# A change to a kernel

A Trainium2 kernel in Tile. Each change is traced through the code before it is run; then its result is given, and at the end why.

## The inputs

From the reference program:

~~~python
D_MODEL = 1024
BATCH = 1
SEQ = 256
DEPTH = 2
DEC_BATCH = 8
DEC_SEQ = 4
PAST_LEN = 2048
PAGE_SIZE = 128
POOL_WINDOWS = (2, 4, 8, 16)
N_POOL_GROUPS = 4
POOL_GROUP_DIM = D_MODEL // 8
POOL_DIM = N_POOL_GROUPS * POOL_GROUP_DIM
POOL_BUF = 15
SSM_INNER = D_MODEL
SSM_HEAD_DIM = 64
SSM_HEADS = SSM_INNER // SSM_HEAD_DIM
SSM_GROUPS = 4
SSM_HEADS_PER_GROUP = SSM_HEADS // SSM_GROUPS
SSM_STATE = 128
CONV_WIDTH = 4
CONV_DIM = SSM_INNER + 2 * SSM_GROUPS * SSM_STATE
SSD_CHUNK = 128
N_MEM = 256
MEM_HEADS = 4
MEM_HEAD_DIM = D_MODEL // 8
MEM_DIM = MEM_HEADS * MEM_HEAD_DIM
N_BRANCH = 3
D_FF = 2816
EPS = 1e-6
IN_SPLITS = (POOL_DIM, SSM_INNER, CONV_DIM, SSM_HEADS, MEM_DIM, N_BRANCH * D_MODEL)
IN_COLS = 7184
F32 = jnp.float32
kernel_name = 'hybrid_pool_ssd_memxattn_macaron_step'
~~~

The reference program's inputs, by name, type and shape:

~~~text
x_prompt: float32 [1, 256, 1024]
x_sample: float32 [8, 4, 1024]
mem_prompt: float32 [1, 256, 1024]
state_pool: float32 [2, 8, 15, 512]
state_conv: float32 [2, 8, 3, 2048]
state_ssm: float32 [2, 8, 16, 64, 128]
cache_mem_k: float32 [2, 8, 256, 4, 128]
cache_mem_v: float32 [2, 8, 256, 4, 128]
ffn1_norm: float32 [2, 1024]
ffn1_w_gate: float32 [2, 1024, 2816]
ffn1_w_up: float32 [2, 1024, 2816]
ffn1_w_down: float32 [2, 2816, 1024]
mix_norm: float32 [2, 1024]
w_in: float32 [2, 1024, 7184]
gate_bias: float32 [2, 3072]
pool_w: float32 [2, 4, 128, 128]
pool_scale: float32 [2, 512]
conv_w: float32 [2, 4, 2048]
conv_b: float32 [2, 2048]
dt_bias: float32 [2, 16]
a_log: float32 [2, 16]
d_skip: float32 [2, 16]
ssm_norm: float32 [2, 1024]
mem_norm: float32 [2, 1024]
w_mem_k: float32 [2, 1024, 512]
w_mem_v: float32 [2, 1024, 512]
w_br_pool: float32 [2, 512, 1024]
w_br_ssm: float32 [2, 1024, 1024]
w_br_mem: float32 [2, 512, 1024]
w_o: float32 [2, 1024, 1024]
ffn2_norm: float32 [2, 1024]
ffn2_w_gate: float32 [2, 1024, 2816]
ffn2_w_up: float32 [2, 1024, 2816]
ffn2_w_down: float32 [2, 2816, 1024]
final_norm: float32 [1024]
~~~

## The kernel

This version passes the check below.

~~~python
from contextlib import ExitStack
import concourse.bass as bass
import concourse.tile as tile
from concourse import mybir
from concourse._compat import with_exitstack
F32 = mybir.dt.float32
F32R = mybir.dt.float32r
AF = mybir.ActivationFunctionType
ALU = mybir.AluOpType
AX = mybir.AxisListType
PSUM = bass.MemoryType.PSUM
L, D, P = 2, 1024, 128
KC = D // P
TP, TS, T = 256, 32, 288
DB, DL = 8, 4
DFF = 2816
FC = DFF // P
NM = 256
EPS = 1e-6
SLAB = 8
N_TILES = L * (2 * 3 * FC * KC + 56 * KC + 2 * 4 * KC + (4 + 8 + 4) * KC + KC * KC)
N_SLABS = N_TILES // SLAB
C_POOL, C_Z, C_XBC, C_DT, C_Q, C_G = 0, 512, 1536, 3584, 3600, 4112
V_F1, V_MIX, V_F2, V_MEM, V_SSM, V_PS, V_GB, V_CW, V_CB, V_DS, V_DT, V_AL = (
    0, 8, 16, 24, 32, 40, 44, 68, 132, 148, 156, 172)
V_N = 188
V_FIN = L * V_N
V_TOT = V_FIN + 8
K_ID, K_M3, K_SL, K_SM, K_SS, K_BM, K_SEL, K_IC = 0, 128, 512, 640, 672, 704, 712, 728
K_TOT = K_IC + 64
H = 16
POOL_W = (2, 4, 8, 16)
UC = 15 + TP + DB * (15 + DL)
CC = 3 + TP + DB * (3 + DL)
def group_order(tiles, cuts):
    for a, b in zip((0,) + cuts[:-1], cuts):
        for t in tiles:
            for k in range(a, b):
                yield t, k
FIRST = (KC - 2, KC)
def ffn_groups(which):
    g, u, d = (f"ffn{which}_w_{x}" for x in ("gate", "up", "down"))
    yield "up", (0, 1), [(g, 0), (u, 0), (g, P), (u, P)], FIRST
    for c in range(2, FC):
        yield "up", (c,), [(g, c * P), (u, c * P)], (KC,)
    cuts = tuple(range(4, FC, 4)) + (FC,)
    for m in range(0, KC, 2):
        yield "down", (m, m + 1), [(d, m * P), (d, m * P + P)], cuts
def mixer_groups():
    def w(kind, c, base, n=KC):
        return kind, (c,), [("w_in", base + c * P)], (n,)
    order = list(range(8, 16)) + list(range(8))
    yield "xbc", tuple(order[:4]), [("w_in", C_XBC + c * P) for c in order[:4]], FIRST
    for c in order[4:]:
        yield w("xbc", c, C_XBC)
    for c in range(8):
        yield w("z", c, C_Z)
    for c in range(4):
        yield w("u", c, C_POOL)
    for c in range(4):
        yield w("q", c, C_Q)
    for c in range(10):
        if c < 8:
            yield w("g0", c, C_G)
        if c >= 2:
            yield "b0", (c - 2,), [("w_br_pool", (c - 2) * P)], (4,)
    for c in range(10):
        if c < 8:
            yield w("g1", c, C_G + D)
        if c >= 2:
            yield "b1", (c - 2,), [("w_br_ssm", (c - 2) * P)], (KC,)
    for c in range(10):
        if c < 8:
            yield w("g2", c, C_G + 2 * D)
        if c >= 2:
            yield "b2", (c - 2,), [("w_br_mem", (c - 2) * P)], (4,)
    yield "o", (0, 1, 2, 3), [("w_o", c * P) for c in range(4)], FIRST
    for c in range(4, 8):
        yield "o", (c,), [("w_o", c * P)], (KC,)
def weight_plan():
    plan = []
    for i in range(L):
        for h in range(4):
            plan += [("w_mem_k", i, k * P, h * P) for k in range(KC)]
        for k in range(KC):
            plan += [("w_mem_v", i, k * P, c * P) for c in range(4)]
    for i in range(L):
        for groups in (ffn_groups(1), mixer_groups(), ffn_groups(2)):
            for _, _, tiles, cuts in groups:
                plan += [(n, i, k * P, c) for (n, c), k in group_order(tiles, cuts)]
    assert len(plan) == N_TILES
    return plan
class Stream:
    def __init__(self, nc, raw_pool, split_pool, wpack):
        self.nc, self.raw_pool, self.split_pool, self.wpack = nc, raw_pool, split_pool, wpack
        self.pos = 0
        self.loaded, self.split_ = {}, {}
        self.n_loaded = self.n_split = 0
        self.work = []
        self.pool_share = 0
    def load_to(self, n):
        while self.n_loaded <= min(n, N_SLABS - 1):
            raw = self.raw_pool.tile([P, SLAB * P], F32, tag="raw", name="raw")
            self.nc.sync.dma_start(out=raw, in_=self.wpack[self.n_loaded])
            self.loaded[self.n_loaded] = raw
            self.n_loaded += 1
    def split_to(self, n):
        nc = self.nc
        while self.n_split <= min(n, N_SLABS - 1):
            raw = self.loaded.pop(self.n_split)
            hi = self.split_pool.tile([P, SLAB * P], F32R, tag="whi", name="whi")
            lo = self.split_pool.tile([P, SLAB * P], F32R, tag="wlo", name="wlo")
            nc.scalar.activation(out=hi, in_=raw, func=AF.Copy)
            eng = nc.gpsimd if self.pool_share and self.n_split % self.pool_share == 0 else nc.vector
            eng.tensor_tensor(out=lo, in0=raw, in1=hi.bitcast(F32), op=ALU.subtract)
            self.split_[self.n_split] = (hi, lo)
            self.n_split += 1
    def take(self, n=1):
        s, j = divmod(self.pos, SLAB)
        if j == 0:
            self.split_.pop(s - 1, None)
            self.tick(s)
        assert j + n <= SLAB
        self.pos += n
        hi, lo = self.split_[s]
        return hi[:, j * P:(j + n) * P], lo[:, j * P:(j + n) * P]
    def tick(self, s):
        self.split_to(s + 2)
        self.load_to(s + 5)
        self.step()
    def step(self):
        for item in list(self.work):
            if item[0] > 0:
                item[0] -= 1
            elif next(item[1], item) is item:
                self.work.remove(item)
    def start(self, gen, delay=0):
        item = [delay, gen]
        self.work.append(item)
        return item
    def finish(self, items=None):
        for item in list(self.work if items is None else items):
            if item in self.work:
                LATE.append((self.pos, item[1].__name__, item[0]))
                for _ in item[1]:
                    pass
                self.work.remove(item)
LATE = []
@with_exitstack
def trunk_kernel(ctx, tc, wpack, xT, memT, vecs, consts, wdt, wpool, hpool, hconv, h0T, kT, vC,
                 o_y, o_pool, o_conv, o_ssm_p, o_ssm_s, o_mk, o_mv):
    nc = tc.nc
    V, A, G, PE = nc.vector, nc.scalar, nc.gpsimd, nc.tensor
    cp = ctx.enter_context(tc.tile_pool(name="cp", bufs=1))
    rawp = ctx.enter_context(tc.tile_pool(name="rawp", bufs=4))
    splp = ctx.enter_context(tc.tile_pool(name="splp", bufs=3))
    up = ctx.enter_context(tc.tile_pool(name="up", bufs=30))
    k4 = ctx.enter_context(tc.tile_pool(name="k4", bufs=5))
    tp = ctx.enter_context(tc.tile_pool(name="tp", bufs=12))
    t2 = ctx.enter_context(tc.tile_pool(name="t2", bufs=4))
    sp = ctx.enter_context(tc.tile_pool(name="sp", bufs=1))
    rp = ctx.enter_context(tc.tile_pool(name="rp", bufs=2))
    pp_ = ctx.enter_context(tc.tile_pool(name="pp", bufs=8, space=PSUM))
    ctx.enter_context(tc.manual_schedule())
    def unit(name, dt=F32):
        return up.tile([P, 2, T], dt, tag="u", name=name)
    def tmp(name, cols=T, parts=P, dt=F32):
        return tp.tile([P, 384], dt, tag="t", name=name)[:parts, :cols]
    def wide(name, parts=P, cols=512, dt=F32):
        return t2.tile([P, 512], dt, tag="t2", name=name)[:parts, :cols]
    def bank(name):
        return pp_.tile([P, 512], F32, tag="b", name=name)
    def tt(out, a, b, op, eng=None):
        (eng or V).tensor_tensor(out=out, in0=a, in1=b, op=op)
    def ts(out, a, s1, op0, s2=None, op1=None):
        if op1 is None:
            V.tensor_scalar(out=out, in0=a, scalar1=s1, scalar2=None, op0=op0)
        else:
            V.tensor_scalar(out=out, in0=a, scalar1=s1, scalar2=s2, op0=op0, op1=op1)
    def stt(out, a, s, b, op0, op1):
        V.scalar_tensor_tensor(out=out, in0=a, scalar=s, in1=b, op0=op0, op1=op1)
    def mm(out, lhsT, rhs, start=True, stop=True):
        PE.matmul(out, lhsT=lhsT, rhs=rhs, start=start, stop=stop)
    def act(out, a, func, **kw):
        A.activation(out=out, in_=a, func=func, **kw)
    W = Stream(nc, rawp, splp, wpack)
    vec = cp.tile([P, V_TOT], F32, name="vec")
    con = cp.tile([P, K_TOT], F32, name="con")
    ident = con[:, K_ID:K_ID + P]
    tri = con[:, K_M3:K_M3 + P]
    ones = con[:, K_M3 + P:K_M3 + 2 * P]
    slt = con[:, K_SL:K_SL + P]
    smk = con[:TS, K_SM:K_SM + TS]
    sst = con[:TS, K_SS:K_SS + TS]
    x = cp.tile([P, KC, T], F32, name="x")
    def col(i, off, c):
        k = i * V_N + off + c
        return vec[:, k:k + 1]
    def hi_of(hi, src, scale=None):
        if scale is None:
            act(hi, src, AF.Copy)
        else:
            act(hi, src, AF.Copy, scale=scale)
    def lo_of(lo, src, hi, scale=None):
        if scale is None:
            tt(lo, src, hi.bitcast(F32), ALU.subtract)
        else:
            stt(lo, src, scale, hi.bitcast(F32), ALU.mult, ALU.subtract)
    def mm3(out, w, xh, xl, first, last):
        mm(out, w[0], xh, first, False)
        mm(out, w[0], xl, False, False)
        mm(out, w[1], xh, False, last)
    def chunk(units, c):
        return units[c // 2][:, c % 2, :]
    def products(tiles, cuts, xs):
        ps = [bank("ps") for _ in tiles]
        for j, k in group_order(range(len(tiles)), cuts):
            mm3(ps[j][:, :T], W.take(), chunk(xs[0], k), chunk(xs[1], k), k == 0, k == cuts[-1] - 1)
        return ps
    def square(acc, src, first):
        if first:
            tt(acc, src, src, ALU.mult, G)
        else:
            sq = tmp("sqr", src.shape[-1])
            tt(sq, src, src, ALU.mult, G)
            tt(acc, acc, sq, ALU.add, G)
    def rstd_cols(accs, starts, width, name):
        n = len(accs) * len(starts)
        ps = bank("ps_" + name)
        for a, acc in enumerate(accs):
            for j, s in enumerate(starts):
                k = a * len(starts) + j
                mm(ps[:, k:k + 1], acc[:, s:s + P], ones[:, 0:1])
        v = sp.tile([P, 12], F32, tag="rs_v", name="rs_v", bufs=2)[:, :n]
        ts(v, ps[:, :n], 1.0 / width, ALU.mult, EPS, ALU.add)
        r = sp.tile([P, 12], F32, tag="rs_r", name="rs_r", bufs=2)[:, :n]
        act(r, v, AF.Sqrt)
        V.reciprocal(out=r, in_=r)
        t = sp.tile([P, 12], F32, tag="rs_t", name="rs_t", bufs=2)[:, :n]
        tt(t, r, r, ALU.mult)
        tt(t, t, v, ALU.mult)
        ts(t, t, -0.5, ALU.mult, 1.5, ALU.add)
        tt(r, r, t, ALU.mult)
        return r
    TOK = (0, P, T - P)
    def spread(r):
        ps = bank("ps_spread")
        mm(ps[:, 0:P], r[:, 0:1].to_broadcast([P, P]), ident)
        mm(ps[:, P:TP], r[:, 1:2].to_broadcast([P, P]), ident)
        mm(ps[:, TP:T], r[:, 2:3].to_broadcast([P, P]), ident[:, P - TS:P])
        return ps
    class Norm:
        def __init__(self, name, gain):
            self.xh = [unit(f"{name}h{j}", F32R) for j in range(KC // 2)]
            self.xl = [unit(f"{name}l{j}", F32R) for j in range(KC // 2)]
            self.acc = rp.tile([P, T], F32, tag="acc", name="acc", bufs=1)
            self.R = rp.tile([P, T], F32, tag="R", name="R_" + name)
            self.gain = gain
        def add(self, c):
            hi_of(chunk(self.xh, c), x[:, c, :], self.gain(c))
            square(self.acc, x[:, c, :], c == 0)
        def add_lo(self, c):
            lo_of(chunk(self.xl, c), x[:, c, :], chunk(self.xh, c), self.gain(c))
        def finish(self):
            r = rstd_cols([self.acc], TOK, D, "norm")
            yield
            ps = spread(r)
            act(self.R, ps[:, :T], AF.Copy)
            yield
        def xs(self):
            return self.xh, self.xl
    def x_update(cs, pss, norm, scale=None):
        for c, ps in zip(cs, pss):
            if scale is None:
                tt(x[:, c, :], ps[:, :T], x[:, c, :], ALU.add)
            else:
                stt(x[:, c, :], ps[:, :T], scale, x[:, c, :], ALU.mult, ALU.add)
            if norm:
                norm.add(c)
        if norm:
            for c in cs:
                norm.add_lo(c)
        if norm and cs[-1] == KC - 1:
            yield
            yield from norm.finish()
    mem = [unit(f"mem{j}") for j in range(KC // 2)]
    nc.sync.dma_start(out=vec, in_=vecs)
    for j in range(KC // 2):
        nc.sync.dma_start(out=mem[j][:, :, :NM], in_=memT[:, 2 * j:2 * j + 2, :])
    W.load_to(1)
    nc.sync.dma_start(out=con, in_=consts)
    W.load_to(4)
    nc.sync.dma_start(out=x, in_=xT)
    Rm = cp.tile([P, NM], F32, name="Rm")
    rv = cp.tile([P, 2], F32, name="rv")
    sel2 = cp.tile([48, H], F32R, name="sel2")
    macc = tmp("macc", NM)
    mhl = []
    def mem_split(i, cs):
        if i == len(mhl):
            mhl.append(([unit(f"memh{j}", F32R) for j in range(KC // 2)],
                        [unit(f"meml{j}", F32R) for j in range(KC // 2)]))
        mh, ml = mhl[i]
        for c in cs:
            s = chunk(mem, c)[:, :NM]
            hi_of(chunk(mh, c)[:, :NM], s, col(i, V_MEM, c))
            lo_of(chunk(ml, c)[:, :NM], s, chunk(mh, c)[:, :NM], col(i, V_MEM, c))
    def mem_norm():
        for c in range(KC):
            square(macc, chunk(mem, c)[:, :NM], c == 0)
        yield
        yield
        r = rstd_cols([macc], (0, P), D, "mem")
        V.tensor_copy(out=rv, in_=r)
        yield
        ps = bank("ps_rm")
        for j in range(2):
            mm(ps[:, j * P:(j + 1) * P], rv[:, j:j + 1].to_broadcast([P, P]), ident)
        act(Rm, ps[:, :NM], AF.Copy)
        act(sel2, con[:48, K_SEL:K_SEL + H], AF.Copy)
    def first_norm(norm):
        for c in range(KC):
            norm.add(c)
            norm.add_lo(c)
            if c % 2:
                yield
        yield from norm.finish()
    def mem_out(i, kps, h, ksb):
        yield
        tt(ksb[:, h, :], kps[:, :NM], Rm, ALU.mult)
        if h == 3:
            yield
            nc.sync.dma_start(out=o_mk[i], in_=ksb)
    def mem_out_v(i, pss, vsb):
        for m in range(2):
            ts(vsb[:, m, :], pss[m], rv[:, m:m + 1], ALU.mult)
        yield
        nc.sync.dma_start(out=o_mv[i], in_=vsb)
    mem_split(0, range(KC))
    W.split_to(1)
    mn = W.start(mem_norm())
    n0 = Norm("n0", lambda c: col(0, V_F1, c))
    for i in range(L):
        mh, ml = mhl[i]
        ksb = k4.tile([P, 4, NM], F32, tag="k4", name="ksb")
        for h in range(4):
            ps = bank("ps_k")
            for k in range(KC):
                mm3(ps[:, :NM], W.take(), chunk(mh, k)[:, :NM], chunk(ml, k)[:, :NM], k == 0, k == KC - 1)
            W.start(mem_out(i, ps, h, ksb), 2 if i == 0 and h < 2 else 0)
        if i == 0:
            W.finish([mn])
            W.start(first_norm(n0))
        vsb = k4.tile([P, 2, 512], F32, tag="k4", name="vsb")
        pss = [bank("ps_v0"), bank("ps_v1")]
        for k in range(KC):
            wh, wl = W.take(4)
            if i == 0 and k % 2 == 0:
                mem_split(1, (k, k + 1))
            for m in range(2):
                s = slice(m * P, (m + 1) * P)
                mm(pss[m], chunk(mh, k)[:, s], wh, k == 0, False)
                mm(pss[m], chunk(mh, k)[:, s], wl, False, False)
                mm(pss[m], chunk(ml, k)[:, s], wh, False, k == KC - 1)
        W.start(mem_out_v(i, pss, vsb))
    def ffn(i, which, cur, nxt):
        hh, hl = [], []
        def evac(c, pg, pu):
            g, h = tmp("fg"), tmp("fh")
            tt(g, pg[:, :T], cur.R, ALU.mult)
            act(g, g, AF.Silu)
            tt(h, pu[:, :T], cur.R, ALU.mult)
            yield
            tt(h, h, g, ALU.mult)
            hi_of(chunk(hh, c), h)
            yield
            lo_of(chunk(hl, c), h, chunk(hh, c))
        ups = []
        norm = None
        for kind, cs, tiles, cuts in ffn_groups(which):
            if kind == "up":
                ps = products(tiles, cuts, cur.xs())
                for j, c in enumerate(cs):
                    if c % 2 == 0:
                        hh.append(unit("hidh", F32R))
                        hl.append(unit("hidl", F32R))
                    ups.append(W.start(evac(c, ps[2 * j], ps[2 * j + 1])))
            else:
                ps = [bank("pd") for _ in tiles]
                for j, k in group_order(range(2), cuts):
                    w = W.take()
                    if k == FC - 2:
                        W.finish(ups)
                    mm3(ps[j][:, :T], w, chunk(hh, k), chunk(hl, k), k == 0, k == FC - 1)
                if nxt and norm is None:
                    norm = Norm(*nxt)
                last = W.start(x_update(cs, ps, norm, 0.5))
        if not nxt:
            W.finish([last])
        return norm
    def mixer(i, cur, nxt):
        hc = sp.tile([P, 16, DB, 3], F32, tag="hc", name="hc")
        nc.sync.dma_start(out=hc, in_=hconv[i])
        co = sp.tile([P, 16, 27], F32, tag="co", name="co")
        wd = sp.tile([P, KC, 16], F32, tag="wd", name="wd")
        nc.sync.dma_start(out=wd, in_=wdt[i])
        wdh = sp.tile([P, KC, 16], F32R, tag="wdh", name="wdh")
        wdl = sp.tile([P, KC, 16], F32R, tag="wdl", name="wdl")
        hi_of(wdh, wd)
        lo_of(wdl, wd, wdh)
        wp_ = sp.tile([P, 4, P], F32, tag="wp", name="wp")
        nc.sync.dma_start(out=wp_, in_=wpool[i])
        hp = sp.tile([P, 4, DB, 15], F32, tag="hp", name="hp")
        nc.sync.dma_start(out=hp, in_=hpool[i])
        def seg(ap):
            return ap.rearrange("p (b t) -> p b t", b=DB)
        xh, xl = cur.xs()
        bc = [unit(f"bc{j}") for j in range(4)]
        xsu = [unit(f"xs{j}") for j in range(4)]
        zu, ub, qu = [], [], []
        def conv(c, ps):
            buf, a = tmp("cbuf", CC), tmp("cacc", CC)
            bs = seg(buf[:, 3 + TP:CC])
            G.memset(buf[:, 0:3], 0.0)
            G.tensor_copy(out=bs[:, :, 0:3], in_=hc[:, c])
            tt(buf[:, 3:3 + TP], ps[:, :TP], cur.R[:, :TP], ALU.mult)
            tt(bs[:, :, 3:7], seg(ps[:, TP:T]), seg(cur.R[:, TP:T]), ALU.mult)
            G.tensor_copy(out=co[:, c, 0:3], in_=buf[:, TP:TP + 3])
            G.tensor_copy(out=seg(co[:, c, 3:27]), in_=bs[:, :, 4:7])
            n = CC - 3
            ts(a[:, :n], buf[:, :n], col(i, V_CW, c), ALU.mult)
            for k in range(1, 4):
                stt(a[:, :n], buf[:, k:k + n], col(i, V_CW, 16 * k + c), a[:, :n], ALU.mult, ALU.add)
            yield
            dst = chunk(xsu, c) if c < 8 else chunk(bc, c - 8)
            act(dst[:, :TP], a[:, :TP], AF.Silu, bias=col(i, V_CB, c))
            act(seg(dst[:, TP:T]), seg(a[:, 3 + TP:CC])[:, :, 0:4], AF.Silu, bias=col(i, V_CB, c))
            if c == 7:
                nc.sync.dma_start(out=o_conv[i], in_=co)
        nst = sp.tile([48, TP], F32R, tag="nst", name="nst")
        nac = sp.tile([H, T], F32, tag="nac", name="nac")
        nact = sp.tile([P, 3, H], F32, tag="nact", name="nact")
        dtt = sp.tile([P, 3, H], F32, tag="dtt", name="dtt")
        wt = sp.tile([P, 3, H], F32, tag="wt", name="wt")
        b01 = sp.tile([P, H], F32, tag="b01", name="b01")
        Ms = sp.tile([TS, H, TS], F32, tag="Ms", name="Ms")
        Eb = sp.tile([P, 8, TS], F32, tag="Eb", name="Eb")
        Ee = sp.tile([P, DB, H], F32, tag="Ee", name="Ee")
        cbm = sp.tile([P, 4, 384], F32, tag="cbm", name="cbm")
        Bt = sp.tile([P, 2, 512], F32, tag="Bt", name="Bt")
        Bst = sp.tile([96, 512], F32R, tag="Bst", name="Bst")
        yoff = sp.tile([P, 8, TS], F32, tag="yoff", name="yoff")
        xss, xst = [], []
        CH = ((0, P), (P, P), (TP, TS))
        def B_(g):
            return chunk(bc, g)
        def C_(g):
            return chunk(bc, 4 + g)
        def dt_work(ps_dt):
            dtr = tmp("dtr", T, H)
            tt(dtr, ps_dt[:H, :T], cur.R[:H], ALU.mult)
            S = [P, 3, H]
            v, e, s, q2, p_, la = (sp.tile(S, F32, tag=f"dt{k}", name=f"dt{k}") for k in range(6))
            G.memset(v[:, 2, :], 0.0)
            G.memset(nst.bitcast(F32), 0.0)
            yield
            pt = bank("ps_dtt")
            for j, (a, n) in enumerate(CH):
                PE.transpose(pt[:n, j * H:(j + 1) * H], dtr[:, a:a + n], ident[:H, :H])
            bias = vec[:, i * V_N + V_DT:i * V_N + V_DT + H]
            tt(v[:, 0:2], pt[:, :2 * H].rearrange("p (a h) -> p a h", a=2),
               bias.unsqueeze(1).to_broadcast([P, 2, H]), ALU.add)
            tt(v[:TS, 2, :], pt[:TS, 2 * H:3 * H], bias[:TS], ALU.add)
            stt(e, v, -1.0, v, ALU.mult, ALU.min)
            act(e, e, AF.Exp)
            ea = sp.tile([P, H], F32, tag="ea", name="ea")
            act(ea, vec[:, i * V_N + V_AL:i * V_N + V_AL + H], AF.Exp)
            yield
            ts(s, e, 2.0, ALU.add)
            V.reciprocal(out=s, in_=s)
            tt(s, s, e, ALU.mult)
            tt(q2, s, s, ALU.mult)
            ts(p_, q2, 1.0 / 15.0, ALU.mult)
            for k in (13, 11, 9, 7, 5, 3):
                stt(p_, p_, 1.0 / k, q2, ALU.add, ALU.mult)
            stt(p_, p_, 1.0, s, ALU.add, ALU.mult)
            ts(v, v, 0.0, ALU.max)
            stt(dtt, p_, 2.0, v, ALU.mult, ALU.add)
            tt(la, dtt, ea.unsqueeze(1).to_broadcast(S), ALU.mult)
            yield
            ph = bank("ps_nac")
            mm(ph[:H, 0:P], la[:, 0, :], tri)
            mm(ph[:H, P:TP], la[:, 1, :], tri)
            mm(ph[:H, TP:T], la[:TS, 2, :], smk)
            pw = bank("ps_suf")
            mm(pw[:, 0:H], slt, la[:, 0, :])
            mm(pw[:, H:2 * H], slt, la[:, 1, :])
            mm(pw[:TS, 2 * H:3 * H], sst, la[:TS, 2, :])
            mm(pw[:, 3 * H:4 * H], slt, la[:, 0, :], True, False)
            mm(pw[:, 3 * H:4 * H], ones, la[:, 1, :], False, True)
            act(nst[0:H, :], ph[:H, :TP], AF.Copy)
            V.tensor_copy(out=nac, in_=ph[:H, :T])
            tt(nst[32:32 + H, :], nac[:, :TP], nst[0:H, :].bitcast(F32), ALU.subtract)
            act(wt[:, 0, :], pw[:, 3 * H:4 * H], AF.Exp, scale=-1.0)
            act(wt[:, 1, :], pw[:, H:2 * H], AF.Exp, scale=-1.0)
            act(wt[:TS, 2, :], pw[:TS, 2 * H:3 * H], AF.Exp, scale=-1.0)
            ts(b01, pw[:, 0:H], -1.0, ALU.mult)
            ex = tmp("dex", TS, H)
            act(ex, nac[:, TP:T], AF.Exp, scale=-1.0)
            bd = tmp("dbd", P, H)
            rb = wide("rbd", H)
            tt(rb.rearrange("p (h t) -> p h t", h=H), nac[:, TP:T].unsqueeze(1).to_broadcast([H, H, TS]),
               ident[:H, :H].unsqueeze(2).to_broadcast([H, H, TS]), ALU.mult)
            tt(bd.rearrange("p (b h) -> p b h", b=DB), seg(ex)[:, :, 3:4].to_broadcast([H, DB, H]),
               ident[:H, :H].unsqueeze(1).to_broadcast([H, DB, H]), ALU.mult)
            yield
            pt = bank("ps_nact")
            for j, (a, n) in enumerate(CH):
                PE.transpose(pt[:n, j * H:(j + 1) * H], nac[:, a:a + n], ident[:H, :H])
            pe = bank("ps_eb")
            for h in range(H):
                mm(pe[64 * (h % 2):64 * (h % 2) + 64, (h // 2) * TS:(h // 2 + 1) * TS],
                   ident[:H, h:h + 1].to_broadcast([H, 64]), ex)
            mm(pe[:, 256:384], ones[:H, :], bd)
            pr = bank("ps_rb")
            mm(pr[:TS, :], ones[:H, :TS], rb)
            V.tensor_copy(out=nact[:, 0:2].rearrange("p a h -> p (a h)"), in_=pt[:, :2 * H])
            V.tensor_copy(out=nact[:TS, 2], in_=pt[:TS, 2 * H:3 * H])
            yield
            V.tensor_copy(out=Eb.rearrange("p a t -> p (a t)"), in_=pe[:, :256])
            V.tensor_copy(out=Ee.rearrange("p b h -> p (b h)"), in_=pe[:, 256:384])
            tt(Ms, nact[:TS, 2, :].unsqueeze(2).to_broadcast([TS, H, TS]),
               pr[:TS, :].rearrange("p (h t) -> p h t", h=H), ALU.subtract)
            ts(Ms, Ms, 0.0, ALU.min)
            act(Ms, Ms, AF.Exp)
        def cb_work():
            def products_of(gs):
                out = []
                for g in gs:
                    ps = bank("ps_cb")
                    mm(ps[:, 0:TP], B_(g)[:, 0:P], C_(g)[:, 0:TP])
                    mm(ps[:, TP:384], B_(g)[:, P:TP], C_(g)[:, P:TP])
                    out.append((g, ps))
                return out
            def masked(todo):
                for g, ps in todo:
                    tt(cbm[:, g, :], ps[:, :384], con[:, K_M3:K_M3 + 384], ALU.mult)
            def turned(j):
                a, n = CH[j]
                pb = bank("ps_bt")
                for g in range(4):
                    PE.transpose(pb[:n, g * P:(g + 1) * P], B_(g)[:, a:a + n], ident)
                return pb
            todo = products_of((0, 1))
            yield
            masked(todo)
            todo = products_of((2, 3))
            yield
            masked(todo)
            ps = bank("ps_cbs")
            for g in range(4):
                mm(ps[:TS, g * TS:(g + 1) * TS], B_(g)[:, TP:T], C_(g)[:, TP:T])
            pb = turned(2)
            yield
            act(Bst[0:TS], pb[:TS], AF.Copy)
            act(Bst[TS:2 * TS], pb[:TS], AF.Copy)
            tt(Bst[2 * TS:], pb[:TS], Bst[0:TS].bitcast(F32), ALU.subtract)
            cs = tmp("cbs", 4 * TS, TS)
            cs3 = cs.rearrange("p (g t) -> p g t", g=4)
            tt(cs3, ps[:TS, :4 * TS].rearrange("p (g t) -> p g t", g=4),
               smk.unsqueeze(1).to_broadcast([TS, 4, TS]), ALU.mult)
            M4 = Ms.rearrange("p (g h) t -> p g h t", g=4)
            tt(M4, M4, cs3.unsqueeze(2).to_broadcast([TS, 4, 4, TS]), ALU.mult)
            pb = [turned(0), turned(1)]
            yield
            for j in range(2):
                act(Bt[:, j, :], pb[j], AF.Copy)
        def xss_work():
            px = [bank("ps_xs0"), bank("ps_xs1")]
            for p in range(8):
                PE.transpose(px[p // 4][:TS, (p % 4) * P:(p % 4 + 1) * P], chunk(xsu, p)[:, TP:T], ident)
            yield
            xw = [wide("xsw", TS) for q in range(2)]
            for q in range(2):
                xss.append(unit(f"xss{q}").rearrange("p a t -> p (a t)")[:TS, :512])
                xst.append(unit(f"xst{q}", F32R).rearrange("p a t -> p (a t)")[:96, :512])
                xs3 = xss[q].rearrange("p (h d) -> p h d", h=8)
                tt(xs3, px[q][:TS, :].rearrange("p (h d) -> p h d", h=8),
                   dtt[:TS, 2, 8 * q:8 * q + 8].unsqueeze(2).to_broadcast([TS, 8, 64]), ALU.mult)
                tt(xw[q].rearrange("p (h d) -> p h d", h=8), xs3,
                   wt[:TS, 2, 8 * q:8 * q + 8].unsqueeze(2).to_broadcast([TS, 8, 64]), ALU.mult, G)
            yield
            for q in range(2):
                act(xst[q][0:TS], xw[q], AF.Copy)
                act(xst[q][2 * TS:], xw[q], AF.Copy)
                tt(xst[q][TS:2 * TS], xw[q], xst[q][0:TS].bitcast(F32), ALU.subtract)
        def sample_state(b):
            hb = k4.tile([P, D], F32, tag="k4", name="hb")
            nc.sync.dma_start(out=hb, in_=h0T[i, b])
            yield
            bm = wide("bm", 96, 512, F32R)
            ts(bm, Bst.bitcast(F32), con[:96, K_BM + b:K_BM + b + 1], ALU.mult)
            yield
            s = slice(DL * b, DL * b + DL)
            py = bank("ps_yo")
            for p in range(8):
                mm(py[:, p * DL:(p + 1) * DL], hb[:, p * P:(p + 1) * P], C_(p // 2)[:, TP + DL * b:TP + DL * b + DL])
            h3 = hb.rearrange("p (h d) -> p h d", h=H)
            tt(h3, h3, Ee[:, b, :].unsqueeze(2).to_broadcast([P, H, 64]), ALU.mult, G)
            pu = [bank("ps_up0"), bank("ps_up1")]
            for g in range(4):
                mm(pu[g // 2][:, (g % 2) * 256:(g % 2 + 1) * 256], bm[:, g * P:(g + 1) * P],
                   xst[g // 2][:, (g % 2) * 256:(g % 2 + 1) * 256])
            yield
            tt(yoff[:, :, s], py[:, :32].rearrange("p (a t) -> p a t", a=8), Eb[:, :, s], ALU.mult)
            for q in range(2):
                tt(hb[:, q * 512:(q + 1) * 512], hb[:, q * 512:(q + 1) * 512], pu[q], ALU.add)
            yield
            nc.sync.dma_start(out=o_ssm_s[i, b], in_=hb)
        def pair(p):
            g = p // 2
            px, prow = bank("ps_x"), bank("ps_row")
            for j in range(2):
                PE.transpose(px[:, j * P:(j + 1) * P], chunk(xsu, p)[:, j * P:(j + 1) * P], ident)
            for j in range(2):
                mm(prow[:, j * TP:(j + 1) * TP], sel2[:, 2 * p + j:2 * p + j + 1].to_broadcast([48, P]), nst)
            yield
            xd, xw = tmp("xd", TP), tmp("xw", TP)
            xd4 = xd.rearrange("p (t h d) -> p t h d", t=2, h=2)
            E = [tmp("E0", 384), tmp("E1", 384)]
            for j in range(2):
                h = 2 * p + j
                pr = prow[:, j * TP:(j + 1) * TP]
                for t_ in range(2):
                    ts(E[j][:, TP * t_:TP * t_ + P], pr[:, t_ * P:(t_ + 1) * P], nact[:, t_, h:h + 1], ALU.subtract,
                       0.0, ALU.max)
                act(E[j][:, P:TP], pr[:, P:TP], AF.Exp, scale=-1.0, bias=b01[:, h:h + 1])
                ed = E[j].rearrange("p (a t) -> p a t", a=3)[:, 0:3:2, :]
                act(ed, ed, AF.Exp, scale=-1.0)
            hs = slice(2 * p, 2 * p + 2)
            tt(xd4, px[:, :TP].rearrange("p (t h d) -> p t h d", t=2, h=2),
               dtt[:, 0:2, hs].unsqueeze(3).to_broadcast([P, 2, 2, 64]), ALU.mult)
            tt(xw.rearrange("p (t h d) -> p t h d", t=2, h=2), xd4,
               wt[:, 0:2, hs].unsqueeze(3).to_broadcast([P, 2, 2, 64]), ALU.mult, G)
            yield
            for j in range(2):
                tt(E[j], E[j], cbm[:, g, :], ALU.mult)
            yield
            py = bank("ps_y")
            for j in range(2):
                h = 2 * p + j
                o = py[64 * j:64 * j + 64]
                a, b = xd[:, 64 * j:64 * j + 64], xd[:, P + 64 * j:P + 64 * j + 64]
                mm(o[:, 0:P], a, E[j][:, 0:P])
                mm(o[:, P:TP], a, E[j][:, P:TP], True, False)
                mm(o[:, P:TP], b, E[j][:, TP:384], False, True)
                mm(o[:, TP:T], xss[h // 8][:, (h % 8) * 64:(h % 8 + 1) * 64], Ms[:, h, :])
            mm(py[:, 320:448], xw[:, 0:P], Bt[:, 0, g * P:(g + 1) * P], True, False)
            mm(py[:, 320:448], xw[:, P:TP], Bt[:, 1, g * P:(g + 1) * P], False, True)
            yield
            yc, st = tmp("yc"), tmp("st", P)
            stt(yc, chunk(xsu, p), col(i, V_DS, p), py[:, :T], ALU.mult, ALU.add)
            act(st, py[:, 320:448], AF.Copy)
            tt(yc[:, TP:T], yc[:, TP:T], yoff[:, p, :], ALU.add)
            tt(chunk(zu, p), chunk(zu, p), yc, ALU.mult)
            yield
            nc.sync.dma_start(out=o_ssm_p[i, p], in_=st)
        ysh, ysl = [], []
        gacc = [None] * 4
        def squares(g):
            gacc[g] = tmp("gacc")
            for j in range(2):
                square(gacc[g], zu[g][:, j, :], j == 0)
            yield
        def group_norm():
            r = rstd_cols(gacc, TOK, D // 4, "gn")
            yield
            ps = [spread(r[:, 3 * g:3 * g + 3]) for g in range(2)]
            yield
            for half in range(2):
                nx = []
                for j in range(2):
                    g = 2 * half + j
                    Rg = tmp("Rg")
                    act(Rg, ps[j][:, :T], AF.Copy)
                    tt(zu[g], zu[g], Rg.unsqueeze(1).to_broadcast([P, 2, T]), ALU.mult)
                    if half == 0:
                        nx.append(spread(r[:, 3 * g + 6:3 * g + 9]))
                    ysh.append(unit(f"ysh{g}", F32R))
                    ysl.append(unit(f"ysl{g}", F32R))
                    for c in range(2):
                        hi_of(ysh[g][:, c, :], zu[g][:, c, :], col(i, V_SSM, 2 * g + c))
                yield
                ps = nx
                for g in (2 * half, 2 * half + 1):
                    for c in range(2):
                        lo_of(ysl[g][:, c, :], zu[g][:, c, :], ysh[g][:, c, :], col(i, V_SSM, 2 * g + c))
        yph, ypl = [], []
        po = sp.tile([P, 4, DB + 1, 15], F32, tag="po", name="po")
        def pool_mix(g, ps):
            u = ub[g]
            us = seg(u[:, 15 + TP:UC])
            w = POOL_W[g]
            tt(u[:, 15:15 + TP], ps[:, :TP], cur.R[:, :TP], ALU.mult)
            tt(us[:, :, 15:19], seg(ps[:, TP:T]), seg(cur.R[:, TP:T]), ALU.mult)
            at, lo, step = u, 0, 1
            while step < w:
                nx = wide("pw", P, UC)
                tt(nx[:, lo + step:UC], at[:, lo + step:UC], at[:, lo:UC - step], ALU.add, G)
                at, lo, step = nx, lo + step, step * 2
            G.tensor_copy(out=po[:, g, 0, :], in_=u[:, TP:TP + 15])
            G.tensor_copy(out=po[:, g, 1:, :], in_=us[:, :, 4:19])
            yield
            if g == 3:
                yield
                nc.sync.dma_start(out=o_pool[i], in_=po)
            d = tmp("pd")
            stt(d[:, :TP], at[:, 15:15 + TP], 1.0 / w, u[:, 15:15 + TP], ALU.mult, ALU.subtract)
            stt(seg(d[:, TP:T]), seg(at[:, 15 + TP:UC])[:, :, 15:19], 1.0 / w, us[:, :, 15:19], ALU.mult, ALU.subtract)
            f = tmp("pf", 16)
            tt(f[:, :w - 1], at[:, 15:14 + w], con[:, K_IC + 16 * g:K_IC + 16 * g + w - 1], ALU.mult)
            tt(d[:, :w - 1], f[:, :w - 1], u[:, 15:14 + w], ALU.subtract)
            yield
            pq = bank("ps_pool")
            mm(pq[:, :T], wp_[:, g, :], d)
            yield
            hi_of(chunk(yph, g), pq[:, :T], col(i, V_PS, g))
            lo_of(chunk(ypl, g), pq[:, :T], chunk(yph, g), col(i, V_PS, g))
        def softmax(ps, n):
            sc = P ** -0.5
            mx = sp.tile([P, 2], F32, tag="mx", name="mx", bufs=4)
            sm = sp.tile([P, 2], F32, tag="sm", name="sm", bufs=4)
            pr = wide("pr")
            V.tensor_reduce(out=mx[:, :n], in_=ps[:, :n * 256].rearrange("p (a m) -> p a m", a=n), axis=AX.X, op=ALU.max)
            ts(mx[:, :n], mx[:, :n], -sc, ALU.mult)
            for a in range(n):
                act(pr[:, a * 256:(a + 1) * 256], ps[:, a * 256:(a + 1) * 256], AF.Exp, scale=sc, bias=mx[:, a:a + 1],
                    accum_out=sm[:, a:a + 1])
            yield
            V.reciprocal(out=sm[:, :n], in_=sm[:, :n])
            for a in range(n):
                ts(pr[:, a * 256:(a + 1) * 256], pr[:, a * 256:(a + 1) * 256], sm[:, a:a + 1], ALU.mult)
            return pr
        ym, ymh, yml = [], [], []
        sT = sp.tile([P, 2, P], F32, tag="sT", name="sT")
        pT = sp.tile([P, 2, P], F32, tag="pT", name="pT")
        def scores(b):
            kb = k4.tile([P, 4, NM], F32, tag="k4", name="kb")
            nc.sync.dma_start(out=kb, in_=kT[i, b])
            yield
            yield
            ps = bank("ps_s")
            for m in range(2):
                for h in range(4):
                    mm(ps[:, m * 16 + h * 4:m * 16 + h * 4 + 4], kb[:, h, m * P:(m + 1) * P],
                       chunk(qu, h)[:, TP + DL * b:TP + DL * b + DL])
            yield
            V.tensor_copy(out=sT[:, :, b * 16:(b + 1) * 16], in_=ps[:, :32].rearrange("p (m a) -> p m a", m=2))
        def sample_weights():
            ps = bank("ps_sm")
            for m in range(2):
                PE.transpose(ps[:, m * P:(m + 1) * P], sT[:, m, :], ident)
            yield
            pr = yield from softmax(ps, 1)
            yield
            pt = bank("ps_pt")
            for m in range(2):
                PE.transpose(pt[:, m * P:(m + 1) * P], pr[:, m * P:(m + 1) * P], ident)
            yield
            act(pT, pt[:, :256].rearrange("p (m a) -> p m a", m=2), AF.Copy)
        def values(b):
            vb = k4.tile([P, 2, 512], F32, tag="k4", name="vb")
            nc.sync.dma_start(out=vb, in_=vC[i, b])
            yield
            yield
            ps = bank("ps_yv")
            for h in range(4):
                for m in range(2):
                    mm(ps[:, h * 4:h * 4 + 4], vb[:, m, h * P:(h + 1) * P], pT[:, m, b * 16 + h * 4:b * 16 + h * 4 + 4],
                       m == 0, m == 1)
            yield
            for u_ in range(2):
                V.tensor_copy(out=ym[u_][:, :, TP + DL * b:TP + DL * b + DL],
                              in_=ps[:, u_ * 8:u_ * 8 + 8].rearrange("p (h t) -> p h t", h=2))
        kv = []
        def load_prompt_kv():
            kp = k4.tile([P, 4, NM], F32, tag="k4", name="kp")
            nc.sync.dma_start(out=kp, in_=o_mk[i])
            vp = k4.tile([P, 2, 512], F32, tag="k4", name="vp")
            nc.sync.dma_start(out=vp, in_=o_mv[i])
            kv.extend((kp, vp))
            yield
        def prompt_head(h):
            ps = bank("ps_sp")
            for t_ in range(2):
                mm(ps[:, t_ * NM:(t_ + 1) * NM], chunk(qu, h)[:, t_ * P:(t_ + 1) * P], kv[0][:, h, :])
            yield
            pr = yield from softmax(ps, 2)
            yield
            pt = bank("ps_ptp")
            for m in range(2):
                for t_ in range(2):
                    PE.transpose(pt[:, m * 256 + t_ * P:m * 256 + (t_ + 1) * P],
                                 pr[:, t_ * 256 + m * P:t_ * 256 + (m + 1) * P], ident)
            yield
            pp = wide("pp")
            act(pp, pt, AF.Copy)
            yield
            pv = bank("ps_pv")
            for m in range(2):
                mm(pv[:, :TP], kv[1][:, m, h * P:(h + 1) * P], pp[:, m * 256:(m + 1) * 256], m == 0, m == 1)
            yield
            V.tensor_copy(out=chunk(ym, h)[:, :TP], in_=pv[:, :TP])
        def mem_split_out():
            for u_ in range(2):
                ymh.append(unit(f"ymh{u_}", F32R))
                yml.append(unit(f"yml{u_}", F32R))
                hi_of(ymh[u_], ym[u_])
            yield
            for u_ in range(2):
                lo_of(yml[u_], ym[u_], ymh[u_])
        def silu_z():
            for g in range(4):
                act(zu[g], zu[g], AF.Silu)
            yield
        def copy_r(dst, ps):
            tt(dst, ps[:, :T], cur.R, ALU.mult)
            yield
        gates, parts = {}, []
        def gate(br, c, ps, dst):
            tt(dst, ps[:, :T], cur.R, ALU.mult)
            act(dst, dst, AF.Sigmoid, bias=col(i, V_GB, br * 8 + c))
            yield
        def merge(br, c, ps):
            g = gates.pop((br, c))
            if br == 0:
                tt(chunk(parts, c), ps[:, :T], g, ALU.mult)
                yield
                return
            m_ = tmp("mg")
            tt(m_, ps[:, :T], g, ALU.mult)
            if br == 1:
                tt(chunk(parts, c), chunk(parts, c), m_, ALU.add, G)
                yield
                return
            tt(m_, chunk(parts, c), m_, ALU.add)
            hi_of(chunk(mgh, c), m_)
            lo_of(chunk(mgl, c), m_, chunk(mgh, c))
            yield
        mgh, mgl = [], []
        norm = None
        items = {}
        first = True
        for kind, cs, tiles, cuts in mixer_groups():
            c = cs[0]
            if kind == "z" and c == 0:
                items["xss"] = W.start(xss_work(), 1)
                items["ss"] = [W.start(sample_state(b), 1 + b) for b in range(DB)]
                W.pool_share = 0
            if kind == "u" and c == 0:
                W.finish(items["conv"])
                items["pairs"] = [W.start(pair(p), 2 + p) for p in range(8)]
                items["sq"] = [W.start(squares(g), 2 + 2 * g + 1 + 5) for g in range(4)]
            if kind == "g0" and c == 0:
                items["kv"] = W.start(load_prompt_kv(), 0)
                items["sc"] = [W.start(scores(b), 2 + b) for b in range(DB)]
                items["ph"] = [W.start(prompt_head(h), 4 + 2 * h) for h in range(4)]
                items["sw"] = W.start(sample_weights(), 14)
                items["va"] = [W.start(values(b), 17 + b) for b in range(DB)]
                ym.extend(unit(f"ym{j}") for j in range(2))
            if kind == "b0" and c == 0:
                W.finish(items["pool"])
                parts.extend(unit(f"part{j}") for j in range(4))
            if kind == "g0" and c == 6:
                W.finish(items["pairs"] + items["sq"])
                items["gn"] = W.start(group_norm(), 0)
            if kind == "b1" and c == 0:
                W.finish([items["gn"]])
            if kind == "g2" and c == 0:
                items["ms"] = W.start(mem_split_out(), 0)
            if kind == "b2" and c == 0:
                W.finish([items["kv"], *items["sc"], *items["ph"], items["sw"], *items["va"], items["ms"]])
                mgh.extend(unit(f"mgh{j}", F32R) for j in range(4))
                mgl.extend(unit(f"mgl{j}", F32R) for j in range(4))
            xs = {"b0": (yph, ypl), "b2": (ymh, yml), "b1": (ysh, ysl), "o": (mgh, mgl)}.get(kind, (xh, xl))
            if kind == "o" and c == 0:
                W.step()
            ps = products(tiles, cuts, xs)
            if kind == "xbc":
                items.setdefault("conv", []).extend(W.start(conv(cc, p_), j) for j, (cc, p_) in enumerate(zip(cs, ps)))
                if first:
                    first = False
                    ps_dt = bank("ps_dt")
                    for k in range(KC):
                        mm3(ps_dt[:16, :T], (wdh[:, k, :], wdl[:, k, :]), chunk(xh, k), chunk(xl, k), k == 0,
                            k == KC - 1)
                    items["dt"] = W.start(dt_work(ps_dt))
                    W.pool_share = 2
                if c == 15:
                    items["cb"] = W.start(cb_work(), 2)
            elif kind == "z":
                if c % 2 == 0:
                    zu.append(unit(f"z{c // 2}"))
                W.start(copy_r(chunk(zu, c), ps[0]))
                if c == 7:
                    W.start(silu_z(), 1)
            elif kind == "u":
                u = unit(f"ub{c}").rearrange("p a t -> p (a t)")[:, :UC]
                ub.append(u)
                G.memset(u[:, 0:15], 0.0)
                G.tensor_copy(out=seg(u[:, 15 + TP:UC])[:, :, 0:15], in_=hp[:, c])
                if c % 2 == 0:
                    yph.append(unit(f"yph{c // 2}", F32R))
                    ypl.append(unit(f"ypl{c // 2}", F32R))
                items.setdefault("pool", []).append(W.start(pool_mix(c, ps[0])))
            elif kind == "q":
                if c % 2 == 0:
                    qu.append(unit(f"q{c // 2}"))
                W.start(copy_r(chunk(qu, c), ps[0]))
            elif kind[0] == "g":
                br = int(kind[1])
                gates[br, c] = tmp("gate")
                W.start(gate(br, c, ps[0], gates[br, c]))
            elif kind[0] == "b":
                W.start(merge(int(kind[1]), c, ps[0]))
            else:
                if norm is None:
                    norm = Norm(*nxt)
                W.start(x_update(cs, ps, norm))
        return norm
    cur = n0
    for i in range(L):
        cur = ffn(i, 1, cur, ("n1", lambda c, i=i: col(i, V_MIX, c)))
        cur = mixer(i, cur, ("n2", lambda c, i=i: col(i, V_F2, c)))
        cur = ffn(i, 2, cur, ("n0", lambda c, i=i: col(i + 1, V_F1, c)) if i + 1 < L else None)
    W.finish()
    acc = rp.tile([P, T], F32, tag="acc", name="facc", bufs=1)
    for c in range(KC):
        square(acc, x[:, c, :], c == 0)
    r = rstd_cols([acc], TOK, D, "fin")
    R = rp.tile([P, T], F32, tag="R", name="Rf")
    ps = spread(r)
    act(R, ps[:, :T], AF.Copy)
    for c in range(KC):
        o = tmp("yo")
        stt(o, x[:, c, :], vec[:, V_FIN + c:V_FIN + c + 1], R, ALU.mult, ALU.mult)
        nc.sync.dma_start(out=o_y[:, c, :], in_=o)
_OUTS = [
    ("o_y", (P, KC, T)),
    ("o_pool", (L, P, 4, DB + 1, 15)),
    ("o_conv", (L, P, 16, 27)),
    ("o_ssm_p", (L, 8, P, 128)),
    ("o_ssm_s", (L, DB, 128, D)),
    ("o_mk", (L, P, 4, NM)),
    ("o_mv", (L, P, 2, 512)),
]
def _constants():
    import numpy as np
    c = np.zeros((P, K_TOT), np.float32)
    c[:, K_ID:K_ID + P] = np.eye(P)
    tri = np.triu(np.ones((P, P)))
    c[:, K_M3:K_M3 + 384] = np.concatenate([tri, np.ones((P, P)), tri], axis=1)
    c[:, K_SL:K_SL + P] = np.tril(np.ones((P, P)), -1)
    c[:TS, K_SM:K_SM + TS] = np.kron(np.eye(DB), np.triu(np.ones((DL, DL))))
    c[:TS, K_SS:K_SS + TS] = np.kron(np.eye(DB), np.tril(np.ones((DL, DL)), -1))
    c[:96, K_BM:K_BM + DB] = np.tile(np.kron(np.eye(DB), np.ones((DL, 1))), (3, 1))
    c[:H, K_SEL:K_SEL + H] = np.eye(H)
    c[32:32 + H, K_SEL:K_SEL + H] = np.eye(H)
    for g in range(4):
        c[:, K_IC + 16 * g:K_IC + 16 * g + 16] = 1.0 / np.arange(1, 17, dtype=np.float32)
    return c
def _layout(inp):
    import numpy as np
    def cat(*a):
        return np.ascontiguousarray(np.concatenate(a, axis=-1))
    def cols(v):
        return v.reshape(-1, P).T
    out = {}
    xall = np.concatenate([inp["x_prompt"].reshape(TP, D), inp["x_sample"].reshape(TS, D)], axis=0)
    out["xT"] = np.ascontiguousarray(xall.reshape(T, KC, P).transpose(2, 1, 0))
    out["memT"] = np.ascontiguousarray(inp["mem_prompt"].reshape(NM, KC, P).transpose(2, 1, 0))
    parts = []
    for i in range(L):
        parts += [cols(inp[n][i]) for n in ("ffn1_norm", "mix_norm", "ffn2_norm", "mem_norm", "ssm_norm",
                                            "pool_scale", "gate_bias", "conv_w", "conv_b")]
        parts.append(cols(np.repeat(inp["d_skip"][i], 64)))
        parts += [np.broadcast_to(inp[n][i], (P, H)) for n in ("dt_bias", "a_log")]
    parts.append(cols(inp["final_norm"]))
    out["vecs"] = cat(*parts)
    out["consts"] = _constants()
    out["wdt"] = np.ascontiguousarray(
        inp["w_in"][:, :, C_DT:C_DT + 16].reshape(L, KC, P, 16).transpose(0, 2, 1, 3))
    out["wpool"] = np.ascontiguousarray(inp["pool_w"].transpose(0, 2, 1, 3))
    out["hpool"] = np.ascontiguousarray(inp["state_pool"].reshape(L, DB, 15, 4, P).transpose(0, 4, 3, 1, 2))
    out["hconv"] = np.ascontiguousarray(inp["state_conv"].reshape(L, DB, 3, 16, P).transpose(0, 4, 3, 1, 2))
    out["h0T"] = np.ascontiguousarray(inp["state_ssm"].reshape(L, DB, D, 128).transpose(0, 1, 3, 2))
    out["kT"] = np.ascontiguousarray(inp["cache_mem_k"].transpose(0, 1, 4, 3, 2))
    out["vC"] = np.ascontiguousarray(
        inp["cache_mem_v"].reshape(L, DB, 2, P, 512).transpose(0, 1, 3, 2, 4))
    return out
def _pack(inp, plan):
    import numpy as np
    buf = np.empty((N_SLABS, P, SLAB * P), np.float32)
    for k, (name, layer, r, c) in enumerate(plan):
        j = (k % SLAB) * P
        buf[k // SLAB, :, j:j + P] = inp[name][layer][r:r + P, c:c + P]
    return buf
def _unlayout(o):
    import numpy as np
    y = o["o_y"].transpose(2, 1, 0).reshape(T, D)
    pool = o["o_pool"].transpose(0, 3, 4, 2, 1).reshape(L, DB + 1, 15, 512)
    conv = o["o_conv"].reshape(L, P, 16, 9, 3).transpose(0, 3, 4, 2, 1).reshape(L, 9, 3, 2048)
    ca = np.ascontiguousarray
    return (
        ca(y[:TP]).reshape(1, TP, D),
        ca(y[TP:]).reshape(DB, DL, D),
        ca(pool[:, :1]),
        ca(conv[:, :1]),
        ca(o["o_ssm_p"]).reshape(L, 1, 16, 64, 128),
        ca(o["o_mk"].transpose(0, 3, 2, 1)).reshape(L, 1, NM, 4, P),
        ca(o["o_mv"].transpose(0, 2, 1, 3)).reshape(L, 1, NM, 4, P),
        ca(pool[:, 1:]),
        ca(conv[:, 1:]),
        ca(o["o_ssm_s"].transpose(0, 1, 3, 2)).reshape(L, DB, 16, 64, 128),
    )
def kernel(**inputs):
    import numpy as np
    import concourse.bacc as bacc
    from concourse.bass_utils import run_bass_kernel_spmd
    inp = {k: np.asarray(v) for k, v in inputs.items()}
    nc = bacc.Bacc("TRN2", target_bir_lowering=False, num_devices=1)
    arrays = _layout(inp)
    args = [nc.dram_tensor("wpack", (N_SLABS, P, SLAB * P), F32, kind="ExternalInput").ap()]
    for name, a in arrays.items():
        args.append(nc.dram_tensor(name, a.shape, F32, kind="ExternalInput").ap())
    for name, shape in _OUTS:
        args.append(nc.dram_tensor(name, shape, F32, kind="ExternalOutput").ap())
    with tile.TileContext(nc) as tc:
        trunk_kernel(tc, *args)
    arrays["wpack"] = _pack(inp, weight_plan())
    r = run_bass_kernel_spmd(nc, [arrays], core_ids=[0])
    return _unlayout(r.results[0])
~~~

## The check

Each version is built for the chip and then run in the instruction-level simulator with its race detector on. The run must end, and the outputs must be finite and agree with the reference within bounds. A version can fail by a data race, a semaphore race, a deadlock, NaN or inf, wrong values, a read of memory that it has not written, or a refusal by the build. The simulator fills memory that was never written with NaN and refuses most reads of bytes that still belong to an earlier tile. Tile gives a tile its slot at its first write; tiles of one tag take their slots in the order in which the code first writes them, while other ready work may be reordered; a deadlock over slots is found when the kernel is built. The race detector takes semaphore waits and drains, with what follows from them, as order. Queue order serves between TensorE's matmuls and transposes, except in the row-tile case below; on another engine it does not order a compute instruction's write after an earlier compute instruction's read, whatever the distance. It also counts as data races, when nothing orders them, two engines on one PSUM bank and 32-partition quadrant, reads included; two matmuls from different row tiles of one tiling mode into one bank and quadrant; and two Pool instructions in which different Q7 cores both read or both write the same 16 partitions, the cores being counted from each operand's start partition. A wait on an engine's compute instruction covers its earlier compute instructions. Most reads of SBUF or PSUM bytes last written under another tensor's name are refused, padding included.

## Change 1, to the kernel above

~~~diff
--- before.py
+++ after.py
@@ -94,8 +94,8 @@
     def __init__(self, nc, raw_pool, split_pool, wpack):
         self.nc, self.raw_pool, self.split_pool, self.wpack = nc, raw_pool, split_pool, wpack
         self.pos = 0
-        self.loaded, self.split_ = {}, {}
-        self.n_loaded = self.n_split = 0
+        self.loaded, self.his, self.split_ = {}, {}, {}
+        self.n_loaded = self.n_hi = self.n_lo = 0
         self.work = []
         self.pool_share = 0
     def load_to(self, n):
@@ -104,17 +104,20 @@
             self.nc.sync.dma_start(out=raw, in_=self.wpack[self.n_loaded])
             self.loaded[self.n_loaded] = raw
             self.n_loaded += 1
-    def split_to(self, n):
+    def split_to(self, n_hi, n_lo):
         nc = self.nc
-        while self.n_split <= min(n, N_SLABS - 1):
-            raw = self.loaded.pop(self.n_split)
-            hi = self.split_pool.tile([P, SLAB * P], F32R, tag="whi", name="whi")
-            lo = self.split_pool.tile([P, SLAB * P], F32R, tag="wlo", name="wlo")
-            nc.scalar.activation(out=hi, in_=raw, func=AF.Copy)
-            eng = nc.gpsimd if self.pool_share and self.n_split % self.pool_share == 0 else nc.vector
-            eng.tensor_tensor(out=lo, in0=raw, in1=hi.bitcast(F32), op=ALU.subtract)
-            self.split_[self.n_split] = (hi, lo)
-            self.n_split += 1
+        while self.n_hi <= min(n_hi, N_SLABS - 1):
+            hi = self.split_pool.tile([P, SLAB * P], F32R, tag="whi", name="whi", bufs=4)
+            nc.scalar.activation(out=hi, in_=self.loaded[self.n_hi], func=AF.Copy)
+            self.his[self.n_hi] = hi
+            self.n_hi += 1
+        while self.n_lo <= min(n_lo, N_SLABS - 1):
+            n = self.n_lo
+            lo = self.split_pool.tile([P, SLAB * P], F32R, tag="wlo", name="wlo", bufs=3)
+            eng = nc.gpsimd if self.pool_share and n % self.pool_share == 0 else nc.vector
+            eng.tensor_tensor(out=lo, in0=self.loaded.pop(n), in1=self.his[n].bitcast(F32), op=ALU.subtract)
+            self.split_[n] = (self.his.pop(n), lo)
+            self.n_lo += 1
     def take(self, n=1):
         s, j = divmod(self.pos, SLAB)
         if j == 0:
@@ -125,7 +128,7 @@
         hi, lo = self.split_[s]
         return hi[:, j * P:(j + n) * P], lo[:, j * P:(j + n) * P]
     def tick(self, s):
-        self.split_to(s + 2)
+        self.split_to(s + 3, s + 2)
         self.load_to(s + 5)
         self.step()
     def step(self):
@@ -156,7 +159,7 @@
     splp = ctx.enter_context(tc.tile_pool(name="splp", bufs=3))
     up = ctx.enter_context(tc.tile_pool(name="up", bufs=30))
     k4 = ctx.enter_context(tc.tile_pool(name="k4", bufs=5))
-    tp = ctx.enter_context(tc.tile_pool(name="tp", bufs=12))
+    tp = ctx.enter_context(tc.tile_pool(name="tp", bufs=11))
     t2 = ctx.enter_context(tc.tile_pool(name="t2", bufs=4))
     sp = ctx.enter_context(tc.tile_pool(name="sp", bufs=1))
     rp = ctx.enter_context(tc.tile_pool(name="rp", bufs=2))
@@ -337,7 +340,7 @@
         yield
         nc.sync.dma_start(out=o_mv[i], in_=vsb)
     mem_split(0, range(KC))
-    W.split_to(1)
+    W.split_to(1, 1)
     mn = W.start(mem_norm())
     n0 = Norm("n0", lambda c: col(0, V_F1, c))
     for i in range(L):
~~~

### Trace

1. Diff, in order.
 - `__init__`: adds the `his` dict; `n_split` becomes `n_hi` and `n_lo`.
 - `split_to`: two loops. ACT writes `whi` (now `bufs=4`); V or G writes `wlo` (`bufs=3`) and pops `loaded` and `his`.
 - `tick`: `split_to(s + 3, s + 2)`, so `hi` runs one slab further ahead.
 - `tp`: 12 slots become 11 (tag "t", 384 fp32 each).
 - Start: `split_to(1, 1)`.

2. Names and keys. At the start, `hi` 0,1 then `lo` 0,1. Tick 0: `hi` 2,3, `lo` 2, load 5. Tick 1: `hi` 4, `lo` 3, load 6. At tick s, `self.loaded[s+3]` was placed by `load_to(s+4)` of tick s-1, and for s=0 by `load_to(4)`. It is popped only by its `lo`, one tick later. `his[n]` is read before `his.pop(n)`. At the end both loops stop at `N_SLABS - 1`. `take` reads `split_[s]`, filled at tick s-2. Keys are sound. A per-tile `bufs=` already occurs in `rs_v`.

3. Weight slots. Does `hi` s+3 overwrite a tile in use? With 4 slots it takes that of `hi` s-1, whose readers are `lo` s-1 (tick s-3) and the matmuls of slab s-1, all written earlier. `lo` s+2 takes the slot of `lo` s-1, also finished. Raw s+5 takes the slot of raw s+1, whose last reader `lo` s+1 ran at tick s-1. Raw 4, loaded before `split_to(1, 1)`, waits for `lo` 0. That needs only raw 0, `mem` and `vec`, all ahead of it on the sync queue. Tile's waits order each reuse.

4. SBUF bytes per partition. cp: 1536+3168+9216+1024+32+64 = 15040. rawp 16384. splp 7·4096 = 28672. up 30·2304 = 69120. k4 20480. tp 11·1536 = 16896. t2 8192. rp 3456.
 sp: the rs tags 384; hc 1536, co 1728, wd/wdh/wdl 1536, wp 2048, hp 1920, nst 1024, nac 1152, nact/dtt/wt 576, b01 64, Ms 2048, Eb 1024, Ee 512, cbm 6144, Bt 4096, Bst 2048, yoff 1024, dt0-5 1152, ea 64, po 2176, mx/sm 256, sT/pT 2048; sum 34560.
 Total 212800. The Trainium skill's SBUF page gives about 208 KiB usable, 212992 bytes. It fits by 192 bytes; with 12 slots in `tp` it would not.

5. Does tag "t" with 11 slots deadlock? Number mixer ticks T0 onward: xbc T0-15, z T16-23, u T24-27, q T28-31, g0/b0 from T32. Pair p starts at T26+p. Its xd, xw, E0, E1 are written at T27+p and last read by PE at T29+p. yc and st come at T30+p, and st leaves by DMA at T31+p. `squares(g)` runs at T32+2g. Pool group 3 writes pd, pf at T30 and uses pd at T31.
 - T30 peak: st0, two sets (8), pd, pf = 11.
 - T31: two sets, pd, yc, st = 11, st0 having gone by an earlier DMA.
 - T32: st2, two sets, gacc0, sqr = 11.
 - T33: two sets, gacc0, yc, st = 11; later, with gate00, 11 again.

6. T34 exceeds it. After st3's DMA, gacc0, gate00 and the sets of pairs 5 and 6 make 10; yc4 is the 11th and st4 a 12th. Can st4 ever get a slot? ACT waits there, but yc4's remaining uses, `tt(yc[:, TP:T], ...)` and the `zu` multiply, sit on V and need nothing from st4. yc4 is released and st4 proceeds. Pair 5's matmuls on PE free four more.

7. Still T34: pair 7's set makes gacc0, gate00, st4, pair 6, pair 7 = 11. Then gacc1 and sqr (G) and gate01 (V) want slots. G stops at gacc1; V later stops at gate01, whose first write must follow sqr's.
 - gacc1 is served by st4's DMA at T35. On the sync queue ahead of it stand raw loads and kb0. The raw load of T35 needs the `lo` written at the start of tick T34, before V stops. kb0 finds a k4 slot beside kp and vp. So st4 goes out.
 - sqr is served by pair 6's set, freed by its PE step at T35. That step needs V's cbm multiply of T34 (listed before the gates), pair 6's xw from G at T33, and a PSUM bank. Banks held: g0 1's result, pair 5's py, g0 2's result, then py6: 4 of 8. The weights of slab T34 were split by tick T32.
 No needed instruction stands behind blocked V or G. sqr runs, then gate01. With 12 slots sqr itself would already have been a 13th tile, so a wait of this kind is not new.

8. T35: yc5 waits for pair 6's release, just shown to come from PE. Afterwards gacc0-1, gate00-02, st5 and pair 7's set make 10. T36: st5 leaves, yc6 and st6 bring 11, yc6 goes, pair 7's set leaves, gacc2 and sqr fit. Later: four gacc, three or four gates, mg and Rg stay under 11.

9. Other phases. conv holds about two cacc plus one cbuf/cacc pair at a time, beside dtr, dex, dbd, cbs: under 10. ffn holds at most two fg/fh pairs plus sqr. The final `yo` tiles number 8. None reaches 11.

10. Does the earlier `hi` put ACT into a cycle? At tick s ACT needs raw s+3, issued at tick s-2, and the matmuls of slab s-1, the same PE point that the three-slot version waited for. Both precede it in the code. During the T34 stall neither PE nor sync needs a later ACT instruction.

11. Operands and values: `hi` is still an ACT copy to F32R and `lo` still raw minus hi on V or G in SBUF. The arithmetic is unchanged.

12. Weighing: the riskiest point is the T34 overflow of tag "t", closed by st4's DMA and pair 6's PE step, which depend on nothing blocked. The 192-byte SBUF margin is the remaining doubt. The forecast is a pass.

Verdict before the run: it passes the check (chance of passing: 78 in 100).

### Result

The version passed the check.

## Why change 1 passed

A near version was refused by the build:

~~~text
ValueError: Not enough space for pool "rp" with 3.375 kb per partition, max_allocated=0 in MemoryType.SB. There was 1.90625 kb per partition left
  Pool allocated at kernel.py:165
  line 1042, in kernel: trunk_kernel(tc, *args)
~~~

From that version to this one:

~~~diff
--- before.py
+++ after.py
@@ -160,5 +160,5 @@
     up = ctx.enter_context(tc.tile_pool(name="up", bufs=30))
     k4 = ctx.enter_context(tc.tile_pool(name="k4", bufs=5))
-    tp = ctx.enter_context(tc.tile_pool(name="tp", bufs=12))
+    tp = ctx.enter_context(tc.tile_pool(name="tp", bufs=11))
     t2 = ctx.enter_context(tc.tile_pool(name="t2", bufs=4))
     sp = ctx.enter_context(tc.tile_pool(name="sp", bufs=1))
~~~

The tightest place is SBUF. `name="whi", bufs=4` adds a 4096-byte slot per partition, and `bufs=11` on `tp` gives back one 384-column fp32 slot, 1536 bytes.

The near version differs only in `bufs=12`. Its message says that pool "rp" needs 3.375 kb (3456 bytes) while 1.90625 kb (1952) is left, a shortfall of 1504 bytes. Removing one 1536-byte slot leaves 3488, so `rp` fits with 32 bytes over. The rule, that all SBUF pools open together must fit in the partition, comes from the message; the sizes come from the code.

The eleven slots must also suffice in the mixer. At the fullest tick, while pairs 5 to 7 overlap the first `squares` and gates, V and G may wait for a slot. The releases come from the `o_ssm_p` store of `st` and from the matmuls in `pair`. Neither needs an instruction queued behind the wait, so it ends.

The earlier `hi` is safe because slab s+3 reuses the slot of slab s-1, already consumed, and `self.loaded.pop(n)` happens only when `lo` is written.

The trace in hindsight. The forecast was right. Step 4 decided the space and steps 6 and 7 the slots. Step 4 is false in "It fits by 192 bytes", repeated in step 12 as "The 192-byte SBUF margin": by the message the margin is 32. Its sum, 212800, recounts correctly. With 12 slots the pools before `rp` take 210880, and 1952 left puts the limit at 212832, 160 below the 212992 assumed from the skill page's approximate 208 KiB. The printed lines do not explain those 160 bytes. Its claim that 12 slots would not fit is confirmed. Step 2 is false in one detail: past the start, `self.loaded[s+3]` is placed by `load_to(s+3)` of tick s-2, as step 10 has it, since `load_to(s+4)` of tick s-1 adds only raw s+4; the key is still present in time. The pass settles the space doubt and, for the build and simulator, the slot doubt of steps 5 to 9; a chip was not run.

To carry over. When one pool gains slots and another loses some to pay for it, add all SBUF pools open together in bytes and treat the skill page's approximate 208 KiB as uncertain by a few hundred bytes. Then trace the reduced tag at its fullest tick and name the instruction that frees each awaited slot.
